# A change to a kernel

A Trainium2 kernel in Tile. Each change is traced through the code before it is run; then its result is given, and at the end why.

## The reference

~~~python
import jax
import jax.numpy as jnp
from jax import lax
import numpy as np
D_MODEL = 1024
BATCH = 1
SEQ = 256
DEPTH = 1
D_MIX = D_MODEL
D_POOL = D_MIX // 2
D_ATTN = D_MIX - D_POOL
POOL_WINDOWS = (2, 4, 8, 16)
N_POOL_GROUPS = len(POOL_WINDOWS)
POOL_GROUP_DIM = D_POOL // N_POOL_GROUPS
HEAD_DIM = 64
N_HEADS = D_ATTN // HEAD_DIM
DILATION_PAIRS = ((128, 1), (512, 4), (2048, 16))
Q_BLOCK = 128
D_PROJ_IN = D_POOL + 3 * D_ATTN
D_FF = 2816
N_MOD = 9
EPS = 1e-6
kernel_name = "hybrid_pool_dilated_attn_macaron_block"
def rmsnorm(x, g):
    xf = x.astype(jnp.float32)
    y = xf * lax.rsqrt(jnp.mean(xf * xf, axis=-1, keepdims=True) + EPS)
    return (y * g.astype(jnp.float32)).astype(x.dtype)
def modulate(n, shift, scale):
    return n * (1 + scale) + shift
def swiglu(n, w_gate, w_up, w_down):
    return (jax.nn.silu(n @ w_gate) * (n @ w_up)) @ w_down
def alibi_slopes(n_heads):
    return jnp.exp2(-8.0 * jnp.arange(1, n_heads + 1, dtype=jnp.float32) / n_heads)
def multiscale_pool(u, w_pool, pool_scale):
    B, S, C = u.shape
    uf = u.astype(jnp.float32)
    cs0 = jnp.pad(jnp.cumsum(uf, axis=1), ((0, 0), (1, 0), (0, 0)))
    t = jnp.arange(S)
    groups = []
    for g, w in enumerate(POOL_WINDOWS):
        sl = slice(g * POOL_GROUP_DIM, (g + 1) * POOL_GROUP_DIM)
        csg = cs0[..., sl]
        lower = jnp.pad(csg[:, :S + 1 - w], ((0, 0), (w - 1, 0), (0, 0)))
        count = jnp.minimum(t + 1, w).astype(jnp.float32)[None, :, None]
        mean = (csg[:, 1:] - lower) / count
        groups.append(mean - uf[..., sl])
    pooled = jnp.stack(groups, axis=2)
    y = jnp.einsum('bsgc,gcd->bsgd', pooled, w_pool.astype(jnp.float32)).reshape(B, S, C)
    return (y * pool_scale.astype(jnp.float32)).astype(u.dtype)
def dilated_attention(q, k, v):
    B, S, H, Dh = q.shape
    n_blk = S // Q_BLOCK
    slopes = alibi_slopes(H)
    scale = Dh ** -0.5
    def block(i):
        t0 = i * Q_BLOCK
        t = t0 + jnp.arange(Q_BLOCK)
        qb = lax.dynamic_slice_in_dim(q, t0, Q_BLOCK, axis=1).astype(jnp.float32) * scale
        mxs, dens, nums = [], [], []
        for window, dil in DILATION_PAIRS:
            dist = dil * jnp.arange(window // dil + 1)
            idx = t[:, None] - dist[None, :]
            valid = idx >= 0
            idx = jnp.maximum(idx, 0)
            kg = jnp.take(k, idx, axis=1).astype(jnp.float32)
            vg = jnp.take(v, idx, axis=1).astype(jnp.float32)
            s = jnp.einsum('bqhd,bqjhd->bqhj', qb, kg)
            s = s - slopes[:, None] * dist.astype(jnp.float32)[None, :]
            s = jnp.where(valid[None, :, None, :], s, -jnp.inf)
            mx = jnp.max(s, axis=-1)
            p = jnp.exp(s - mx[..., None])
            dens.append(jnp.sum(p, axis=-1))
            nums.append(jnp.einsum('bqhj,bqjhd->bqhd', p, vg))
            mxs.append(mx)
        m_all = jnp.stack(mxs)
        w_r = jnp.exp(m_all - jnp.max(m_all, axis=0))
        num = sum(w_r[r][..., None] * nums[r] for r in range(len(DILATION_PAIRS)))
        den = sum(w_r[r] * dens[r] for r in range(len(DILATION_PAIRS)))
        return (num / den[..., None]).astype(q.dtype)
    out = lax.map(block, jnp.arange(n_blk))
    return jnp.moveaxis(out, 0, 1).reshape(B, S, H, Dh)
def hybrid_mixer(n, w_in, w_pool, pool_scale, w_out):
    B, S, _ = n.shape
    z = n @ w_in
    u, q, k, v = jnp.split(z, [D_POOL, D_POOL + D_ATTN, D_POOL + 2 * D_ATTN], axis=-1)
    y_pool = multiscale_pool(u, w_pool, pool_scale)
    hs = (B, S, N_HEADS, HEAD_DIM)
    y_attn = dilated_attention(q.reshape(hs), k.reshape(hs), v.reshape(hs)).reshape(B, S, D_ATTN)
    return jnp.concatenate([y_pool, y_attn], axis=-1) @ w_out
def setup_inputs(seed: int = 0) -> dict:
    key = jax.random.key(seed)
    ks = jax.random.split(key, 20)
    f32 = jnp.float32
    L, D = DEPTH, D_MODEL
    def nrm(k, shape, fan_in, mult=1.0):
        return jax.random.normal(k, shape, f32) * (mult * fan_in ** -0.5)
    def gain(k, shape):
        return 1.0 + 0.05 * jax.random.normal(k, shape, f32)
    return {
        "x": jax.random.normal(ks[0], (BATCH, SEQ, D), f32),
        "c": jax.random.normal(ks[1], (BATCH, D), f32),
        "w_ada": nrm(ks[2], (L, D, N_MOD * D), D, 0.5),
        "b_ada": 0.02 * jax.random.normal(ks[3], (L, N_MOD * D), f32),
        "g_ffn1": gain(ks[4], (L, D)),
        "w1_gate": nrm(ks[5], (L, D, D_FF), D),
        "w1_up": nrm(ks[6], (L, D, D_FF), D),
        "w1_down": nrm(ks[7], (L, D_FF, D), D_FF),
        "g_mix": gain(ks[8], (L, D)),
        "w_in": nrm(ks[9], (L, D, D_PROJ_IN), D),
        "w_pool": nrm(ks[10], (L, N_POOL_GROUPS, POOL_GROUP_DIM, POOL_GROUP_DIM), POOL_GROUP_DIM),
        "pool_scale": gain(ks[11], (L, D_POOL)),
        "w_out": nrm(ks[12], (L, D_MIX, D), D_MIX),
        "g_ffn2": gain(ks[13], (L, D)),
        "w2_gate": nrm(ks[14], (L, D, D_FF), D),
        "w2_up": nrm(ks[15], (L, D, D_FF), D),
        "w2_down": nrm(ks[16], (L, D_FF, D), D_FF),
        "g_final": gain(ks[17], (D,)),
    }
def reference(x, c, w_ada, b_ada, g_ffn1, w1_gate, w1_up, w1_down, g_mix, w_in, w_pool,
              pool_scale, w_out, g_ffn2, w2_gate, w2_up, w2_down, g_final):
    h = x
    for l in range(DEPTH):
        mod = (jax.nn.silu(c) @ w_ada[l] + b_ada[l])[:, None, :]
        sh1, sc1, gt1, sh2, sc2, gt2, sh3, sc3, gt3 = jnp.split(mod, N_MOD, axis=-1)
        n = modulate(rmsnorm(h, g_ffn1[l]), sh1, sc1)
        h = h + 0.5 * gt1 * swiglu(n, w1_gate[l], w1_up[l], w1_down[l])
        n = modulate(rmsnorm(h, g_mix[l]), sh2, sc2)
        h = h + gt2 * hybrid_mixer(n, w_in[l], w_pool[l], pool_scale[l], w_out[l])
        n = modulate(rmsnorm(h, g_ffn2[l]), sh3, sc3)
        h = h + 0.5 * gt3 * swiglu(n, w2_gate[l], w2_up[l], w2_down[l])
    return rmsnorm(h, g_final)
_drawn_inputs = setup_inputs
def setup_inputs(seed=0):
    import zlib
    import numpy as np
    out = dict(_drawn_inputs(seed))
    spreads = {}
    factors = {'b_ada': 2.884, 'g_ffn1': 7.643, 'g_mix': 5.079, 'pool_scale': 5.448, 'g_ffn2': 7.552}
    for name, (base, spread) in spreads.items():
        noise = np.random.default_rng([zlib.crc32(name.encode()), seed]).standard_normal(out[name].shape)
        drawn = base * np.exp(spread * noise) if base else spread * noise
        out[name] = jnp.asarray(drawn.astype(out[name].dtype))
    for name, factor in factors.items():
        out[name] = (out[name] * factor).astype(out[name].dtype)
    return out
~~~

## The kernel

This version passes the check below. Lines that stand in the diff are not repeated here, as marked.

~~~python
from contextlib import ExitStack
import numpy as np
import concourse.bass as bass
import concourse.tile as tile
from concourse import mybir
from concourse.bass import ts
from concourse.masks import make_identity
from concourse._compat import with_exitstack
F32 = mybir.dt.float32
F32R = mybir.dt.float32r
AF = mybir.ActivationFunctionType
ALU = mybir.AluOpType
AX = mybir.AxisListType
P = 128
S = 256
NT = S // P
D = 1024
KD = D // P
DFF = 2816
NCH = DFF // 256
NMOD = 9
HEADS = 8
DH = 64
WINDOWS = (2, 4, 8, 16)
# ... lines 25 to 30 stand in the diff
    def both(sc, sh):
        return [("ada", (sc * KD + j, sh * KD + j)) for j in range(KD)]
    def ffn(f, first):
# ... lines 34 to 42 stand in the diff
            out.append(u)
            want = (i + 1) * len(extra) // len(main)
            out += extra[done:want]
            done = want
        return out
    order = []
# ... lines 49 to 55 stand in the diff
    order += weave(mix[:-1], third) + mix[-1:]
    order += weave(ffn(1, 0)[:-8], pairs(GT3)) + ffn(1, 0)[-8:]
    return order
def pack(inp):
    def f(name):
        return np.asarray(inp[name])
    adaT = f("w_ada")[0].T.reshape(NMOD * KD, P, D)
    gu, down = [], []
    for i in (1, 2):
        g = f(f"w{i}_gate")[0].reshape(KD, P, NCH, 256)
        u = f(f"w{i}_up")[0].reshape(KD, P, NCH, 256)
        gu.append(np.stack([g, u], axis=3))
        down.append(f(f"w{i}_down")[0].reshape(NCH, 2, P, D))
    win = f("w_in")[0].reshape(2, 4, P, 4, 512)
    wout = f("w_out")[0].reshape(4, 2, P, D)
    order = plan()
    w = np.empty((len(order), P, 2048), np.float32)
    for i, (kind, a) in enumerate(order):
        if kind == "ada":
            w[i].reshape(P, 2, D)[:] = adaT[list(a)].transpose(1, 0, 2)
        elif kind == "lead":
            w[i].reshape(P, LEAD, 2, 256)[:] = gu[a[0]][a[1], :, :LEAD]
        elif kind == "gu":
            w[i].reshape(P, 4, 2, 256)[:] = gu[a[0]][4 * a[2]:4 * a[2] + 4, :, a[1]].transpose(1, 0, 2, 3)
        elif kind == "down":
            w[i].reshape(P, 2, D)[:] = down[a[0]][a[1]].transpose(1, 0, 2)
        elif kind == "win":
            w[i].reshape(P, 4, 512)[:] = win[a[1], :, :, a[0]].transpose(1, 0, 2)
        else:
            w[i].reshape(P, 2, D)[:] = wout[a].transpose(1, 0, 2)
    vec = np.concatenate([
        f("b_ada")[0].reshape(NMOD * KD, P).T,
        f("g_ffn1")[0].reshape(KD, P).T,
        f("g_mix")[0].reshape(KD, P).T,
        f("g_ffn2")[0].reshape(KD, P).T,
        f("pool_scale")[0].reshape(4, P).T,
    ], axis=1)
    x = f("x")[0].reshape(NT, P, D).transpose(1, 0, 2).reshape(P, NT * D)
    wpool = f("w_pool")[0].transpose(1, 0, 2).reshape(P, 4 * P)
    return {
        "w": w, "vec": np.ascontiguousarray(vec), "x": np.ascontiguousarray(x),
        "c": np.ascontiguousarray(f("c")), "gf": np.ascontiguousarray(f("g_final")).reshape(1, D),
        "wpool": np.ascontiguousarray(wpool), "band": band(), "bias": bias_table(),
    }
def band():
    t = np.arange(S)
    out = np.zeros((P, 4, 2 * P + 16), np.float32)
    for g, win in enumerate(WINDOWS):
        cnt = np.minimum(t + 1, win).astype(np.float64)
        d = t[None, :] - t[:, None]
        b = np.where((d >= 0) & (d < win), 1.0 / cnt[None, :], 0.0) - (d == 0)
        out[:, g, :P + 16] = b[:P, :P + 16]
        out[:, g, P + 16:] = b[P:, P:]
    return out
def bias_table():
    d = P + np.arange(P)[:, None] - np.arange(S)[None, :]
    cnt = (d <= 128).astype(int) + (d % 4 == 0) + (d % 16 == 0)
    ok = (d >= 0) & (cnt > 0)
    out = np.empty((P, HEADS, S), np.float32)
    for h in range(HEADS):
        slope = 2.0 ** -(8.0 * (h + 1) / HEADS)
        out[:, h] = np.where(ok, np.log(np.maximum(cnt, 1)) - slope * d, -1e30)
    return out.reshape(P, HEADS * S)
@with_exitstack
def block_kernel(ctx, tc, w, vec, x, c, gf, wpool, bandd, biasd, out):
# ... lines 121 to 149 stand in the diff
        kind, a = order[i]
        raw = rawp.tile([P, 2048], F32, name=f"raw{i}", tag="raw")
        nc.sync.dma_start(raw, w[i])
        if kind == "ada":
            for s, m in enumerate(a):
# ... lines 155 to 200 stand in the diff
                a, s = acol[:, which * KD + j:which * KD + j + 1], mod[:, shm * KD + j:shm * KD + j + 1]
                if i % 2:
                    nc.scalar.activation(n32[:, i, :], pt[:, i, :], AF.Identity, bias=s, scale=a)
                else:
                    nc.vector.tensor_scalar(n32[:, i, :], pt[:, i, :], a, s, ALU.mult, ALU.add)
            split(nh[:, 4 * b:4 * b + 4, :], nl[:, 4 * b:4 * b + 4, :], n32)
        return nh, nl
    def scale_cols(which, scm, goff, lo=0, hi=KD):
        nc.vector.scalar_tensor_tensor(
# ... lines 210 to 222 stand in the diff
            tmp = work.tile([P, 512], F32, name=f"res{tag}{t}{b}", tag="t2", bufs=3)
            nc.vector.tensor_tensor(tmp, accs[b], g[:, ts(b, 512)], ALU.mult)
            hs = h[:, t * D + b * 512:t * D + b * 512 + 512]
# ... lines 226 to 233 stand in the diff
            hi, lo = want("gu", (f, ci, hf))
            for k in range(4):
# ... lines 236 to 356 stand in the diff
            hi, lo = want("win", (ci, hf))
            for k in range(4):
# ... lines 359 to 380 stand in the diff
                                       ALU.mult, ALU.add)
        mx = work.tile([P, 2], F32, name=f"mx{hd}", tag="mx", bufs=4)
        den = work.tile([P, 2], F32, name=f"den{hd}", tag="den", bufs=4)
        rec = work.tile([P, 2], F32, name=f"rec{hd}", tag="rec", bufs=4)
        for t, sl in ((0, slice(0, P)), (1, slice(P, 3 * P))):
            nc.vector.tensor_reduce(mx[:, t:t + 1], p[:, sl], axis=AX.X, op=ALU.max, negate=True)
            nc.scalar.activation(p[:, sl], p[:, sl], AF.Exp, bias=mx[:, t:t + 1], accum_out=den[:, t:t + 1])
        nc.vector.reciprocal(rec, den)
        for t, sl in ((0, slice(0, P)), (1, slice(P, 3 * P))):
            nc.vector.tensor_scalar(p[:, sl], p[:, sl], rec[:, t:t + 1], None, ALU.mult)
        probs[hd] = p
    def heads_out(hp, v, y):
# ... lines 393 to 400 stand in the diff
        ps = psp.tile([P, S], F32, name=f"yt{hp}", tag="ps")
        for e in range(2):
            hd = 2 * hp + e
            o = slice(e * DH, e * DH + DH)
            mm(ps[o, :], v[0][:, ts(hd, DH)], pts[e][:, 0:S], start=True, stop=False)
            mm(ps[o, P:S], v[1][:, ts(hd, DH)], pts[e][:, S:384], start=False, stop=True)
        for t in range(NT):
            split(y[t][0][:, 4 + hp, :], y[t][1][:, 4 + hp, :], ps[:, ts(t, P)])
    def pool_group(g, u, y):
        ps = psp.tile([P, S], F32, name=f"po{g}", tag="ps")
# ... lines 411 to 417 stand in the diff
        sc = vecs[:, PS + g:PS + g + 1]
        for t in range(NT):
            yh, yl = y[t]
            nc.scalar.activation(yh[:, g, :], p2[:, ts(t, P)], AF.Copy, scale=sc)
            nc.vector.scalar_tensor_tensor(yl[:, g, :], p2[:, ts(t, P)], sc, yh[:, g, :].bitcast(F32),
                                           ALU.mult, ALU.subtract)
# ... lines 424 to 477 stand in the diff
    ps10 = ffn_chunk(1, 1, n3, 0)
    pr10 = swiglu(1, 1, 0, ps10)
    finish2(1)
    ps01 = ffn_chunk(1, 0, n3, 1)
    pr01 = swiglu(1, 0, 1, ps01)
    acc3 = new_acc("f1")
    hid = [hidden_t(1, 0, 0, pr00), hidden_t(1, 0, 1, pr01)]
    ps11 = ffn_chunk(1, 1, n3, 1)
# ... lines 486 to 501 stand in the diff
_INS = ["w", "vec", "x", "c", "gf", "wpool", "band", "bias"]
_OUTS = [((S, D), "float32")]
def kernel(**inputs):
    import concourse.bacc as _bacc
    from concourse.bass_utils import run_bass_kernel_spmd as _run
    packed = pack(inputs)
    nc = _bacc.Bacc("TRN2", target_bir_lowering=False, num_devices=1)
    arrays, args = {}, []
    for name in _INS:
        a = np.ascontiguousarray(packed[name])
        arrays[f"in_{name}_dram"] = a
        args.append(nc.dram_tensor(f"in_{name}_dram", a.shape, mybir.dt.from_np(a.dtype), kind="ExternalInput").ap())
    for i, (shape, dtype) in enumerate(_OUTS):
        dt = mybir.dt.from_np(np.dtype(dtype))
        args.append(nc.dram_tensor(f"out_{i}_dram", shape, dt, kind="ExternalOutput").ap())
    with tile.TileContext(nc) as tc:
        block_kernel(tc, *args)
    r = _run(nc, [arrays], core_ids=[0])
    return np.asarray(r.results[0]["out_0_dram"]).reshape(1, S, D)
~~~

## The check

Each version is built for the chip and then run in the instruction-level simulator with its race detector on. The run must end, and the outputs must be finite and agree with the reference within bounds. A version can fail by a data race, a semaphore race, a deadlock, NaN or inf, wrong values, a read of memory that it has not written, or a refusal by the build. The simulator fills memory that was never written with NaN and refuses most reads of bytes that still belong to an earlier tile. Tile gives a tile its slot at its first write; tiles of one tag take their slots in the order in which the code first writes them, while other ready work may be reordered; a deadlock over slots is found when the kernel is built.

## Change 1, to the kernel above

~~~diff
--- before.py
+++ after.py
@@ -25,6 +25,10 @@
 EPS = 1e-6
 SH1, SC1, GT1, SH2, SC2, GT2, SH3, SC3, GT3 = range(NMOD)
 LEAD = 4
+HOLD = 3
+AHEAD = 5
+URGENT = 400
+SPLITS = 2
 def plan():
     def pairs(m):
         return [("ada", (m * KD + 2 * i, m * KD + 2 * i + 1)) for i in range(KD // 2)]
@@ -34,9 +38,9 @@
         units = []
         for ci in range(first, NCH):
             units += [("gu", (f, ci, 0)), ("gu", (f, ci, 1))]
-            if ci > 0:
+            if 0 < ci < NCH - HOLD + 1:
                 units.append(("down", (f, ci - 1)))
-        return units + [("down", (f, NCH - 1))]
+        return units + [("down", (f, ci)) for ci in range(NCH - HOLD, NCH)]
     def weave(main, extra):
         out, done = [], 0
         for i, u in enumerate(main):
@@ -49,7 +53,8 @@
     lead = both(SC1, SH1)
     for j in range(KD):
         order += [lead[j], ("lead", (0, j))]
-    f1 = [("down", (0, ci)) for ci in range(LEAD - 1)] + ffn(0, LEAD)
+    f1 = ffn(0, LEAD)
+    f1 = f1[:2] + [("down", (0, ci)) for ci in range(LEAD - 1)] + f1[2:]
     third = both(SC3, SH3)
     order += weave(f1, pairs(GT1) + both(SC2, SH2) + pairs(GT2))
     mix = [("win", (ci, h)) for ci in (1, 2, 3, 0) for h in range(2)] + [("wout", i) for i in range(4)]
@@ -121,29 +126,40 @@
     nc = tc.nc
     order = plan()
     const = ctx.enter_context(tc.tile_pool(name="const", bufs=1))
-    rawp = ctx.enter_context(tc.tile_pool(name="rawp", bufs=5))
-    hip = ctx.enter_context(tc.tile_pool(name="hip", bufs=4))
-    lop = ctx.enter_context(tc.tile_pool(name="lop", bufs=4))
+    rawp = ctx.enter_context(tc.tile_pool(name="rawp", bufs=4))
+    hip = ctx.enter_context(tc.tile_pool(name="hip", bufs=5))
+    lop = ctx.enter_context(tc.tile_pool(name="lop", bufs=5))
     npool = ctx.enter_context(tc.tile_pool(name="npool", bufs=3))
-    mp = ctx.enter_context(tc.tile_pool(name="mp", bufs=4))
     work = ctx.enter_context(tc.tile_pool(name="work", bufs=2))
+    dram = ctx.enter_context(tc.tile_pool(name="dram", bufs=1, space=bass.MemoryType.DRAM))
     accp = ctx.enter_context(tc.tile_pool(name="accp", bufs=4, space=bass.MemoryType.PSUM))
     psp = ctx.enter_context(tc.tile_pool(name="psp", bufs=4, space=bass.MemoryType.PSUM))
     mm = nc.tensor.matmul
-    cb = const.tile([P, D], F32, name="cb")
-    nc.sync.dma_start(cb, c.to_broadcast([P, D]))
+    urgent = lambda: tc.high_priority(offset=URGENT)
+    ffn1_pool = tc.tile_pool(name="ffn1", bufs=1, reuse_waits="tile")
+    fp = [ffn1_pool.__enter__()]
+    h = const.tile([P, NT * D], F32, name="h")
+    crow = fp[0].tile([1, D], F32, name="crow")
     vecs = const.tile([P, vec.shape[1]], F32, name="vecs")
-    nc.sync.dma_start(vecs, vec)
-    h = const.tile([P, NT * D], F32, name="h")
+    nc.sync.dma_start(h[:, 0:D], x[:, 0:D])
+    nc.scalar.dma_start(crow, c)
+    nc.sync.dma_start(h[:, D:2 * D], x[:, D:2 * D])
+    nc.scalar.dma_start(vecs, vec)
     G1, GM, G2, PS = NMOD * KD, NMOD * KD + KD, NMOD * KD + 2 * KD, NMOD * KD + 3 * KD
     mod = const.tile([P, NMOD * KD], F32, name="mod")
     acol = const.tile([P, 3 * KD], F32, name="acol")
     ident = const.tile([P, P], F32, name="ident")
     make_identity(nc, ident)
+    wide = const.tile([P, P], F32, name="wide")
+    nc.vector.tensor_scalar(wide, ident, float(D) ** 0.5, None, ALU.mult)
     mhalf = const.tile([P, 1], F32, name="mhalf")
     nc.gpsimd.memset(mhalf, -0.5)
+    ones = const.tile([1, P], F32, name="ones")
+    nc.vector.memset(ones, 1.0)
+    cb = const.tile([P, D], F32, name="cb")
     pos = [0]
     ready = {}
+    place = {u: i for i, u in enumerate(order)}
     def fetch():
         i = pos[0]
         pos[0] += 1
@@ -155,46 +171,52 @@
                 junk = work.tile([P, D], mybir.dt.bfloat16, name=f"junk{m}", tag="junk", bufs=1)
                 nc.vector.tensor_tensor_reduce(
                     junk, raw[:, ts(s, D)], cb, 1.0, vecs[:, m:m + 1], ALU.mult, ALU.add, mod[:, m:m + 1])
-            return None
+            return
         hi = hip.tile([P, 2048], F32R, name=f"hi{i}", tag="hi")
         lo = lop.tile([P, 2048], F32R, name=f"lo{i}", tag="lo")
-        nc.scalar.copy(hi, raw)
-        nc.vector.tensor_tensor(lo, raw, hi.bitcast(F32), ALU.subtract)
+        parts = 4 if i == 1 else SPLITS
+        n = 2048 // parts
+        for s in range(parts):
+            nc.scalar.copy(hi[:, ts(s, n)], raw[:, ts(s, n)])
+            nc.vector.tensor_tensor(lo[:, ts(s, n)], raw[:, ts(s, n)], hi[:, ts(s, n)].bitcast(F32), ALU.subtract)
         ready[(kind, a)] = (hi, lo)
-        return hi
     def want(kind, a):
-        while (kind, a) not in ready:
+        i = place[(kind, a)]
+        n = sum(1 for k, _ in order[i + 1:pos[0]] if k != "ada") if pos[0] > i else -1
+        while pos[0] < len(order) and n < AHEAD:
+            n += order[pos[0]][0] != "ada"
             fetch()
         return ready[(kind, a)]
     def split(hi_ap, lo_ap, src):
         nc.scalar.copy(hi_ap, src)
         nc.vector.tensor_tensor(lo_ap, src, hi_ap.bitcast(F32), ALU.subtract)
-    def rstd_of(sums, tag):
+    def scaled_ident(t, tag):
+        ss = work.tile([P, 2], F32, name=f"ss{tag}", tag="ss")
+        for b in range(2):
+            sq = work.tile([P, 512], F32, name=f"sq{tag}{b}", tag="t2", bufs=3)
+            nc.scalar.activation(sq, h[:, t * D + b * 512:t * D + b * 512 + 512], AF.Square, accum_out=ss[:, b:b + 1])
         v = work.tile([P, 1], F32, name=f"v{tag}", tag="v")
-        nc.vector.tensor_scalar(v, sums, 1.0 / D, EPS, ALU.mult, ALU.add)
+        nc.vector.tensor_scalar(v, ss[:, 0:1], ss[:, 1:2], D * EPS, ALU.add, ALU.add)
         r = work.tile([P, 1], F32, name=f"r{tag}", tag="r")
         nc.gpsimd.tensor_tensor(r, v, mhalf, ALU.pow)
         return r
-    def square_sum(t, sq, tag):
-        ss = work.tile([P, 2], F32, name=f"ss{tag}", tag="ss")
-        for b in range(2):
-            nc.scalar.activation(sq[:, ts(b, 512)], h[:, t * D + b * 512:t * D + b * 512 + 512], AF.Square,
-                                 accum_out=ss[:, b:b + 1])
-        s1 = work.tile([P, 1], F32, name=f"s1{tag}", tag="s1")
-        nc.vector.tensor_tensor(s1, ss[:, 0:1], ss[:, 1:2], ALU.add)
-        return rstd_of(s1, tag)
+    def normed_t(t, r, b, tag):
+        dg = work.tile([P, P], F32, name=f"dg{tag}{b}", tag="dg")
+        if b == 0:
+            nc.vector.tensor_scalar(dg, wide, r, None, ALU.mult)
+            normed_t.dg = dg
+        pt = psp.tile([P, 4, P], F32, name=f"xt{tag}{b}", tag="ps")
+        for i in range(4):
+            mm(pt[:, i, :], h[:, t * D + (4 * b + i) * P:t * D + (4 * b + i + 1) * P], normed_t.dg, start=True, stop=True)
+        return pt
     def new_n(tag):
         return (npool.tile([P, KD, P], F32R, name=f"nh{tag}", tag="nh"),
                 npool.tile([P, KD, P], F32R, name=f"nl{tag}", tag="nl"))
     def norm_mod(t, which, shm, tag):
-        xs = mp.tile([P, D], F32, name=f"xs{tag}", tag="m")
-        r = square_sum(t, xs, tag)
-        nc.vector.tensor_scalar(xs, h[:, ts(t, D)], r, None, ALU.mult)
+        r = scaled_ident(t, tag)
         nh, nl = new_n(tag)
         for b in range(2):
-            pt = psp.tile([P, 4, P], F32, name=f"xt{tag}{b}", tag="ps")
-            for i in range(4):
-                nc.tensor.transpose(pt[:, i, :], xs[:, ts(4 * b + i, P)], ident)
+            pt = normed_t(t, r, b, tag)
             n32 = work.tile([P, 4, P], F32, name=f"n32{tag}{b}", tag="t2", bufs=3)
             for i in range(4):
                 j = 4 * b + i
@@ -210,13 +232,14 @@
             acol[:, which * KD + lo:which * KD + hi], mod[:, scm * KD + lo:scm * KD + hi], 1.0,
             vecs[:, goff + lo:goff + hi], ALU.add, ALU.mult)
     def gate_rows(gtm, factor):
-        g = mp.tile([P, D], F32, name=f"gt{gtm}", tag="gt", bufs=1)
-        for b in range(2):
-            pt = psp.tile([P, 4, P], F32, name=f"gp{gtm}{b}", tag="ps")
-            for i in range(4):
-                j = gtm * KD + 4 * b + i
-                nc.tensor.transpose(pt[:, i, :], mod[:, j:j + 1].to_broadcast([P, P]), ident)
-            nc.scalar.activation(g[:, ts(b, 512)], pt.rearrange("p a b -> p (a b)"), AF.Copy, scale=factor)
+        pt = psp.tile([KD, P], F32, name=f"gp{gtm}", tag="ps")
+        nc.tensor.transpose(pt, mod[:, ts(gtm, KD)], ident)
+        sb = work.tile([KD, P], F32, name=f"gs{gtm}", tag="gs", bufs=1)
+        nc.scalar.activation(sb, pt, AF.Copy, scale=factor)
+        d = dram.tile([KD, P], F32, name=f"gd{gtm}", tag=f"gd{gtm}")
+        nc.scalar.dma_start(d, sb)
+        g = work.tile([P, D], F32, name=f"gt{gtm}", tag="gt", bufs=1)
+        nc.scalar.dma_start(g, d.rearrange("(o a) b -> o (a b)", o=1).to_broadcast([P, D]))
         return g
     def residual(t, accs, g, tag):
         for b in range(2):
@@ -226,8 +249,8 @@
             nc.vector.tensor_tensor(hs, hs, tmp, ALU.add)
     def gemm(ps, nh, nl, k, whi, wlo, first, last):
         mm(ps, nh[:, k, :], whi, start=first, stop=False)
-        mm(ps, nh[:, k, :], wlo, start=False, stop=False)
-        mm(ps, nl[:, k, :], whi, start=False, stop=last)
+        mm(ps, nl[:, k, :], whi, start=False, stop=False)
+        mm(ps, nh[:, k, :], wlo, start=False, stop=last)
     def ffn_chunk(f, ci, n, t):
         ps = psp.tile([P, 512], F32, name=f"gu{f}_{ci}_{t}", tag="ps")
         for hf in range(2):
@@ -236,121 +259,120 @@
                 gemm(ps, n[t][0], n[t][1], 4 * hf + k, hi[:, ts(k, 512)], lo[:, ts(k, 512)],
                      hf == 0 and k == 0, hf == 1 and k == 3)
         return ps
-    def swiglu(f, ci, t, ps):
-        sg = fp[0].tile([P, 256], F32, name=f"sg{f}_{ci}_{t}", tag="sg", bufs=2)
-        nc.scalar.activation(sg, ps[:, 0:256], AF.Silu)
-        pr = fp[0].tile([P, 256], F32, name=f"pr{f}_{ci}_{t}", tag="pr", bufs=4)
-        nc.vector.tensor_tensor(pr, sg, ps[:, 256:512], ALU.mult)
+    def swiglu(f, ci, t, ps, tag="pr", bufs=4):
+        with urgent():
+            sg = fp[0].tile([P, 256], F32, name=f"sg{f}_{ci}_{t}", tag="sg", bufs=2)
+            nc.scalar.activation(sg, ps[:, 0:256], AF.Silu)
+            pr = fp[0].tile([P, 256], F32, name=f"pr{f}_{ci}_{t}", tag=tag, bufs=bufs)
+            nc.vector.tensor_tensor(pr, sg, ps[:, 256:512], ALU.mult)
         return pr
     def hidden_t(f, ci, t, pr):
         pt = psp.tile([P, 2, P], F32, name=f"ht{f}_{ci}_{t}", tag="ps")
         for i in range(2):
             nc.tensor.transpose(pt[:, i, :], pr[:, ts(i, P)], ident)
-        hh = fp[0].tile([P, 2, P], F32R, name=f"hh{f}_{ci}_{t}", tag="hh", bufs=3)
-        hl = fp[0].tile([P, 2, P], F32R, name=f"hl{f}_{ci}_{t}", tag="hl", bufs=3)
-        split(hh, hl, pt)
+        hh = fp[0].tile([P, 2, P], F32R, name=f"hh{f}_{ci}_{t}", tag="hh", bufs=6)
+        hl = fp[0].tile([P, 2, P], F32R, name=f"hl{f}_{ci}_{t}", tag="hl", bufs=6)
+        with urgent():
+            split(hh, hl, pt)
         return hh, hl
-    def down(f, ci, t, hid, accs):
+    def down(f, ci, t, hid, accs, banks=(0, 1)):
         hi, lo = want("down", (f, ci))
         hh, hl = hid
         for k in range(2):
             first, last = ci == 0 and k == 0, ci == NCH - 1 and k == 1
-            for b in range(2):
-                mm(accs[b], hh[:, k, :], hi[:, k * D + b * 512:k * D + b * 512 + 512], start=first, stop=False)
-            for b in range(2):
-                mm(accs[b], hh[:, k, :], lo[:, k * D + b * 512:k * D + b * 512 + 512], start=False, stop=False)
-            for b in range(2):
-                mm(accs[b], hl[:, k, :], hi[:, k * D + b * 512:k * D + b * 512 + 512], start=False, stop=last)
+            for (a, ww, st, sp) in ((hh, hi, first, False), (hl, hi, False, False), (hh, lo, False, last)):
+                for b in banks:
+                    mm(accs[b], a[:, k, :], ww[:, k * D + b * 512:k * D + b * 512 + 512], start=st, stop=sp)
     def new_acc(tag):
         return [[accp.tile([P, 512], F32, name=f"acc{tag}{t}{b}", tag="acc") for b in range(2)] for t in range(NT)]
-    def ffn_rest(f, ci0, n, prev, accs, finish, pending=()):
-        for ci in range(ci0, NCH - 1):
+    def ffn_rest(f, ci0, n, prev, accs, finish):
+        hid = {}
+        for ci in range(ci0, NCH):
             ps0 = ffn_chunk(f, ci, n, 0)
             pr0 = swiglu(f, ci, 0, ps0)
-            hid = [hidden_t(f, ci - 1, t, prev[t]) for t in range(NT)] if prev else None
+            hid[ci - 1] = [hidden_t(f, ci - 1, t, prev[t]) for t in range(NT)]
             ps1 = ffn_chunk(f, ci, n, 1)
             pr1 = swiglu(f, ci, 1, ps1)
-            if hid:
+            if ci - 1 < NCH - HOLD:
                 for t in range(NT):
-                    down(f, ci - 1, t, hid[t], accs[t])
+                    down(f, ci - 1, t, hid[ci - 1][t], accs[t])
             prev = [pr0, pr1]
-        ci = NCH - 1
-        ps0 = ffn_chunk(f, ci, n, 0)
-        pr0 = swiglu(f, ci, 0, ps0)
-        hid = [hidden_t(f, ci - 1, t, prev[t]) for t in range(NT)]
-        down(f, ci - 1, 0, hid[0], accs[0])
-        hid0 = hidden_t(f, ci, 0, pr0)
-        down(f, ci, 0, hid0, accs[0])
-        ps1 = ffn_chunk(f, ci, n, 1)
-        pr1 = swiglu(f, ci, 1, ps1)
-        finish(0)
-        down(f, ci - 1, 1, hid[1], accs[1])
-        hid1 = hidden_t(f, ci, 1, pr1)
-        down(f, ci, 1, hid1, accs[1])
-    nc.scalar.activation(cb, cb, AF.Silu)
-    fetch()
-    nc.sync.dma_start(h, x)
-    xT = [mp.tile([P, 4, S], F32, name=f"xT{b}", tag="m") for b in range(2)]
+        last = range(NCH - HOLD, NCH)
+        hid[NCH - 1] = []
+        for t in range(NT):
+            for ci in last:
+                if ci == NCH - 1:
+                    hid[ci].append(hidden_t(f, ci, t, prev[t]))
+                if t == 0:
+                    down(f, ci, t, hid[ci][t], accs[t])
+            if t == 1:
+                for b in range(2):
+                    for ci in last:
+                        down(f, ci, t, hid[ci][t], accs[t], (b,))
+            if t == 0:
+                finish(0)
+    for b in range(2):
+        pc = psp.tile([P, 512], F32, name=f"pc{b}", tag="ps")
+        mm(pc, ones, crow[:, ts(b, 512)], start=True, stop=True)
+        nc.scalar.activation(cb[:, ts(b, 512)], pc, AF.Silu)
+    xT = fp[0].tile([P, KD, S], F32, name="xT")
     for t in range(NT):
-        xs = mp.tile([P, D], F32, name=f"xsx{t}", tag="m")
-        r = square_sum(t, xs, f"x{t}")
-        nc.vector.tensor_scalar(xs, h[:, ts(t, D)], r, None, ALU.mult)
+        r = scaled_ident(t, f"x{t}")
         for b in range(2):
-            pt = psp.tile([P, 4, P], F32, name=f"xt{t}{b}", tag="ps")
-            for i in range(4):
-                nc.tensor.transpose(pt[:, i, :], xs[:, ts(4 * b + i, P)], ident)
-            (nc.scalar.copy if b else nc.vector.tensor_copy)(xT[b][:, :, ts(t, P)], pt)
-    fp = [None]
-    ffn1_pool = tc.tile_pool(name="ffn1", bufs=1)
-    fp[0] = ffn1_pool.__enter__()
+            pt = normed_t(t, r, b, f"x{t}")
+            (nc.scalar.copy if b else nc.vector.tensor_copy)(xT[:, 4 * b:4 * b + 4, ts(t, P)], pt)
     n1 = [new_n(f"a{t}") for t in range(NT)]
     lead = [[(psp if t else accp).tile([P, 512], F32, name=f"ld{t}{ci}", tag="ps" if t else "acc")
              for t in range(NT)] for ci in range(LEAD)]
     for j in range(KD):
         hi, lo = want("lead", (0, j))
-        scale_cols(0, SC1, G1, j, j + 1)
-        n32 = work.tile([P, S], F32, name=f"n32a{j}", tag="t2", bufs=3)
-        nc.vector.tensor_scalar(n32, xT[j // 4][:, j % 4, :], acol[:, j:j + 1], mod[:, SH1 * KD + j:SH1 * KD + j + 1],
-                                ALU.mult, ALU.add)
-        for t in range(NT):
-            nh, nl = n1[t]
-            split(nh[:, j, :], nl[:, j, :], n32[:, ts(t, P)])
-        for t in range(NT):
-            nh, nl = n1[t]
-            for ci in range(LEAD):
-                gemm(lead[ci][t], nh, nl, j, hi[:, ts(ci, 512)], lo[:, ts(ci, 512)], j == 0, j == KD - 1)
-    prs = []
-    for ci in range(LEAD):
-        row = []
-        for t in range(NT):
-            sg = fp[0].tile([P, 256], F32, name=f"sgl{ci}{t}", tag="sg", bufs=2)
-            nc.scalar.activation(sg, lead[ci][t][:, 0:256], AF.Silu)
-            pr = fp[0].tile([P, 256], F32, name=f"prl{ci}{t}", tag="prl", bufs=8)
-            nc.vector.tensor_tensor(pr, sg, lead[ci][t][:, 256:512], ALU.mult)
-            row.append(pr)
-        prs.append(row)
-    acc = new_acc("f0")
-    for ci in range(LEAD - 1):
-        hid = [hidden_t(0, ci, t, prs[ci][t]) for t in range(NT)]
-        for t in range(NT):
-            down(0, ci, t, hid[t], acc[t])
+        with urgent():
+            scale_cols(0, SC1, G1, j, j + 1)
+            n32 = work.tile([P, S], F32, name=f"n32a{j}", tag="t2", bufs=3)
+            nc.scalar.activation(n32, xT[:, j, :], AF.Identity, bias=mod[:, SH1 * KD + j:SH1 * KD + j + 1],
+                                 scale=acol[:, j:j + 1])
+            for t in range(NT):
+                nh, nl = n1[t]
+                split(nh[:, j, :], nl[:, j, :], n32[:, ts(t, P)])
+        passes = ((0, hi), (1, hi), (0, lo))
+        items = [(ci, t) for ci in range(LEAD) for t in range(NT)]
+        if j < KD - 1:
+            steps = [(p, it) for p in range(3) for it in items]
+        else:
+            steps = [(p, it) for it in items for p in range(3)]
+        for p, (ci, t) in steps:
+            a, ww = passes[p]
+            mm(lead[ci][t], n1[t][a][:, j, :], ww[:, ts(ci, 512)], start=j == 0 and p == 0, stop=j == KD - 1 and p == 2)
+    prs = [[swiglu(0, ci, t, lead[ci][t], "prl", 8) for t in range(NT)] for ci in range(LEAD)]
     nm = {}
     def finish1(t):
-        if t == 0:
-            nm["g"] = gate_rows(GT1, 0.5)
-            scale_cols(1, SC2, GM)
-        residual(t, acc[t], nm["g"], "a")
-        nm[t] = norm_mod(t, 1, SH2, f"b{t}")
-    ffn_rest(0, LEAD, n1, prs[LEAD - 1], acc, finish1)
+        with urgent():
+            if t == 0:
+                scale_cols(1, SC2, GM)
+            residual(t, acc[t], nm["g"], "a")
+            nm[t] = norm_mod(t, 1, SH2, f"b{t}")
+    ps40 = ffn_chunk(0, LEAD, n1, 0)
+    pr40 = swiglu(0, LEAD, 0, ps40)
+    hids = [[hidden_t(0, ci, t, prs[ci][t]) for t in range(NT)] for ci in range(2)]
+    ps41 = ffn_chunk(0, LEAD, n1, 1)
+    pr41 = swiglu(0, LEAD, 1, ps41)
+    acc = new_acc("f0")
+    for ci in range(LEAD):
+        if ci > 1:
+            hids.append([hidden_t(0, ci, t, prs[ci][t]) for t in range(NT)])
+        for t in range(NT):
+            down(0, ci, t, hids[ci][t], acc[t])
+    nm["g"] = gate_rows(GT1, 0.5)
+    ffn_rest(0, LEAD + 1, n1, [pr40, pr41], acc, finish1)
     ffn1_pool.__exit__(None, None, None)
-    mix_pool = tc.tile_pool(name="mix", bufs=1)
+    mix_pool = tc.tile_pool(name="mix", bufs=1, reuse_waits="tile")
     xp = mix_pool.__enter__()
     bias = xp.tile([P, HEADS * S], F32, name="bias")
-    bands = xp.tile([P, 4, 272], F32, name="bands")
+    bands = xp.tile([P, 4, 2 * P + 16], F32, name="bands")
     wp = xp.tile([P, 4 * P], F32, name="wp")
-    nc.sync.dma_start(bias, biasd)
-    nc.sync.dma_start(bands, bandd)
-    nc.sync.dma_start(wp, wpool)
+    nc.scalar.dma_start(bias, biasd)
+    nc.scalar.dma_start(bands, bandd)
+    nc.scalar.dma_start(wp, wpool)
     def zchunk(ci, t, tag):
         ps = accp.tile([P, 512], F32, name=f"zp{ci}{t}", tag="acc")
         for hf in range(2):
@@ -359,22 +381,23 @@
                 gemm(ps, nm[t][0], nm[t][1], 4 * hf + k, hi[:, ts(k, 512)], lo[:, ts(k, 512)],
                      hf == 0 and k == 0, hf == 1 and k == 3)
         z = xp.tile([P, 512], F32, name=f"z{ci}{t}", tag=f"z{tag}", bufs=2)
-        (nc.vector.tensor_copy if t else nc.scalar.copy)(z, ps)
+        with urgent():
+            (nc.vector.tensor_copy if t else nc.scalar.copy)(z, ps)
         return z
     def heads_t(z, dst, t, tag):
         pt = psp.tile([P, 4, P], F32, name=f"qt{tag}{t}", tag="ps")
         for i in range(4):
             nc.tensor.transpose(pt[:, i, :], z[:, ts(i, P)], ident)
         (nc.vector.tensor_copy if t else nc.scalar.copy)(dst[:, :, ts(t, P)], pt)
-    qT = mp.tile([P, 4, S], F32, name="qT", tag="m")
-    kT = mp.tile([P, 4, S], F32, name="kT", tag="m")
+    qT = xp.tile([P, 4, S], F32, name="qT")
+    kT = xp.tile([P, 4, S], F32, name="kT")
     probs = {}
     def scores(hd):
         hp, o = hd // 2, (hd % 2) * DH
         ps = psp.tile([P, 384], F32, name=f"sc{hd}", tag="ps")
         mm(ps[:, 0:P], qT[o:o + DH, hp, 0:P], kT[o:o + DH, hp, 0:P], start=True, stop=True)
         mm(ps[:, P:3 * P], qT[o:o + DH, hp, P:S], kT[o:o + DH, hp, :], start=True, stop=True)
-        p = xp.tile([P, 384], F32, name=f"p{hd}", tag="p", bufs=4)
+        p = xp.tile([P, 384], F32, name=f"p{hd}", tag="p", bufs=3)
         nc.vector.scalar_tensor_tensor(p[:, 0:P], ps[:, 0:P], DH ** -0.5, bias[:, hd * S + P:hd * S + S],
                                        ALU.mult, ALU.add)
         nc.vector.scalar_tensor_tensor(p[:, P:3 * P], ps[:, P:3 * P], DH ** -0.5, bias[:, ts(hd, S)],
@@ -393,8 +416,8 @@
         pts = []
         for hd in (2 * hp, 2 * hp + 1):
             pt = psp.tile([P, 3, P], F32, name=f"pt{hd}", tag="ps")
-            for i, blk in enumerate((0, 1, 2)):
-                nc.tensor.transpose(pt[:, i, :], probs[hd][:, ts(blk, P)], ident)
+            for i in range(3):
+                nc.tensor.transpose(pt[:, i, :], probs[hd][:, ts(i, P)], ident)
             sb = xp.tile([P, 384], F32, name=f"pts{hd}", tag="pts", bufs=2)
             (nc.vector.tensor_copy if hd % 2 else nc.scalar.copy)(sb, pt.rearrange("p a b -> p (a b)"))
             pts.append(sb)
@@ -411,7 +434,7 @@
         mm(ps[:, 0:P], u[0][:, ts(g, P)], bands[:, g, 0:P], start=True, stop=True)
         mm(ps[:, P:S], u[1][:, ts(g, P)], bands[:, g, P + 16:], start=True, stop=False)
         mm(ps[:, P:P + 16], u[0][:, ts(g, P)], bands[:, g, P:P + 16], start=False, stop=True)
-        pl = xp.tile([P, S], F32, name=f"pl{g}", tag="pl", bufs=2)
+        pl = xp.tile([P, S], F32, name=f"pl{g}", tag="pl", bufs=1)
         nc.scalar.copy(pl, ps)
         p2 = psp.tile([P, S], F32, name=f"pw{g}", tag="ps")
         mm(p2, wp[:, ts(g, P)], pl, start=True, stop=True)
@@ -424,54 +447,58 @@
     q0 = zchunk(1, 0, "t")
     k0 = zchunk(2, 0, "t")
     finish1(1)
-    heads_t(q0, qT, 0, "q")
-    heads_t(k0, kT, 0, "k")
+    with urgent():
+        heads_t(q0, qT, 0, "q")
+        heads_t(k0, kT, 0, "k")
     q1 = zchunk(1, 1, "t")
     k1 = zchunk(2, 1, "t")
     v0 = zchunk(3, 0, "v")
-    heads_t(q1, qT, 1, "q")
-    heads_t(k1, kT, 1, "k")
-    for hd in range(2):
-        scores(hd)
+    with urgent():
+        heads_t(q1, qT, 1, "q")
+        heads_t(k1, kT, 1, "k")
+        for hd in range(4):
+            scores(hd)
     v1 = zchunk(3, 1, "v")
-    for hd in range(2, 4):
-        scores(hd)
     y = [new_n(f"y{t}") for t in range(NT)]
     v = (v0, v1)
     u0 = zchunk(0, 0, "u")
-    heads_out(0, v, y)
-    for hd in range(4, 6):
-        scores(hd)
+    with urgent():
+        heads_out(0, v, y)
+        for hd in range(4, 6):
+            scores(hd)
+        heads_out(1, v, y)
+        for hd in range(6, 8):
+            scores(hd)
     u1 = zchunk(0, 1, "u")
-    heads_out(1, v, y)
-    for hd in range(6, 8):
-        scores(hd)
-    for g in range(4):
-        pool_group(g, (u0, u1), y)
+    with urgent():
+        for g in range(4):
+            pool_group(g, (u0, u1), y)
     heads_out(2, v, y)
     heads_out(3, v, y)
     acc2 = new_acc("m")
-    def wout(t):
+    def wout(t, banks):
         for i in range(4):
             hi, lo = want("wout", i)
             yh, yl = y[t]
             for kk in range(2):
                 k = 2 * i + kk
-                for (a, ww, st, sp) in ((yh, hi, k == 0, False), (yh, lo, False, False), (yl, hi, False, k == KD - 1)):
-                    for b in range(2):
+                for (a, ww, st, sp) in ((yh, hi, k == 0, False), (yl, hi, False, False), (yh, lo, False, k == KD - 1)):
+                    for b in banks:
                         mm(acc2[t][b], a[:, k, :], ww[:, kk * D + b * 512:kk * D + b * 512 + 512], start=st, stop=sp)
     n3 = {}
     def finish2(t):
-        if t == 0:
-            nm["g2"] = gate_rows(GT2, 1.0)
-            scale_cols(2, SC3, G2)
-        residual(t, acc2[t], nm["g2"], "m")
-        n3[t] = norm_mod(t, 2, SH3, f"c{t}")
-    wout(0)
+        with urgent():
+            if t == 0:
+                scale_cols(2, SC3, G2)
+            residual(t, acc2[t], nm["g2"], "m")
+            n3[t] = norm_mod(t, 2, SH3, f"c{t}")
+    nm["g2"] = gate_rows(GT2, 1.0)
+    wout(0, (0, 1))
     finish2(0)
-    wout(1)
+    wout(1, (0,))
+    wout(1, (1,))
     mix_pool.__exit__(None, None, None)
-    ffn2_pool = tc.tile_pool(name="ffn2", bufs=1)
+    ffn2_pool = tc.tile_pool(name="ffn2", bufs=1, reuse_waits="tile")
     fp[0] = ffn2_pool.__enter__()
     ps00 = ffn_chunk(1, 0, n3, 0)
     pr00 = swiglu(1, 0, 0, ps00)
@@ -486,16 +513,23 @@
     pr11 = swiglu(1, 1, 1, ps11)
     for t in range(NT):
         down(1, 0, t, hid[t], acc3[t])
-    gfb = mp.tile([P, D], F32, name="gfb", tag="m")
+    gfb = fp[0].tile([P, D], F32, name="gfb")
+    nc.scalar.dma_start(gfb, gf.to_broadcast([P, D]))
+    nm["g3"] = gate_rows(GT3, 0.5)
     def finish3(t):
-        if t == 0:
-            nm["g3"] = gate_rows(GT3, 0.5)
-            nc.sync.dma_start(gfb, gf.to_broadcast([P, D]))
-        residual(t, acc3[t], nm["g3"], "f")
-        o = mp.tile([P, D], F32, name=f"o{t}", tag="m")
-        r = square_sum(t, o, f"o{t}")
-        nc.vector.scalar_tensor_tensor(o, h[:, ts(t, D)], r, gfb, ALU.mult, ALU.mult)
-        nc.sync.dma_start(out[t * P:(t + 1) * P, :], o)
+        with urgent():
+            residual(t, acc3[t], nm["g3"], "f")
+            r = scaled_ident(t, f"o{t}")
+            o = fp[0].tile([P, D], F32, name=f"o{t}", tag="o", bufs=2)
+            rr = work.tile([P, 1], F32, name=f"rr{t}", tag="rr")
+            nc.vector.tensor_scalar(rr, r, float(D) ** 0.5, None, ALU.mult)
+            for b in range(2):
+                sl = ts(b, 512)
+                nc.vector.tensor_tensor(o[:, sl], h[:, t * D + b * 512:t * D + b * 512 + 512], gfb[:, sl], ALU.mult)
+            nc.vector.tensor_scalar(o[:, 0:512], o[:, 0:512], rr, None, ALU.mult)
+            nc.sync.dma_start(out[t * P:(t + 1) * P, 0:512], o[:, 0:512])
+            nc.scalar.activation(o[:, 512:D], o[:, 512:D], AF.Copy, scale=rr)
+            nc.scalar.dma_start(out[t * P:(t + 1) * P, 512:D], o[:, 512:D])
     ffn_rest(1, 2, n3, [pr10, pr11], acc3, finish3)
     finish3(1)
     ffn2_pool.__exit__(None, None, None)
~~~

### Trace

1. The hunks in order.
- Constants: HOLD=3, AHEAD=5, URGENT, SPLITS.
- `ffn()` in the plan: the last three downs go to the end. `f1` starts with two gu units, then downs 0 to 2.
- Pools: rawp 4, hip and lop 5, `mp` removed, a DRAM pool added.
- Prologue: `crow`, `ones`, `wide`, and `cb` through PE.
- `want` fetches ahead. The conversion is split into parts.
- Norm: `scaled_ident` returns `r`, and `normed_t` uses tag "dg" and a matmul against a diagonal. `gate_rows` goes through a [KD,P] transpose and DRAM.
- gemm, down and ffn_rest: pass order, `banks`, held downs, tags hh/hl with 6 buffers.
- Lead phase, finish1 and the mix pool (p with 3 buffers, pl with 1).
- wout by bank; gate_rows(GT2) before wout.
- End: `gfb`, gate_rows(GT3) moved ahead of `ffn_rest`, and the output in halves.

2. Norm arithmetic. Does the diagonal give the same value? `v = ss0 + ss1 + D*EPS`, `r = v^-0.5`, `wide = sqrt(D)*I`, so dg holds (mean+EPS)^-0.5 on the diagonal. `mm(pt[:, i, :], h block, dg)` computes h_block.T @ dg, which is [feature, token], as the transpose gave. For b=1 a new `dg` tile is named but never written, so it takes no slot; the read goes through `normed_t.dg` from b=0. Four start=True matmuls in one bank do not accumulate, and the Trainium skill's PSUM page says first_mm clears bits and not data, so earlier blocks stay. Finish3 multiplies by `rr = r*sqrt(D)`. This place closes.

3. Look-ahead against slots. With i the wanted unit, `n` reaches 5, so units i to i+5 are written in code before i is read: six tiles on five slots. Is that a cycle? The write of i+5 waits for the release of i, and the readers of i do not need i+5. Other ready work may be reordered, so these readers proceed. Longest spans: downs 8, 9, 10 (three live), win 1 and 2 (four live), wout (four live), gu of chunks 0 and 1 in FFN 2 (four live). None exceeds five, and unit order matches use.

4. Held hidden tiles. NCH=11, so `last` is 8, 9, 10. The loop ci=5..10 makes hid 4..9, and downs run for 4..7. Hid 8 and 9 hold four hh slots, and hid 10 adds one per t: six tiles, six slots. Start falls only at ci=0, k=0; stop falls on the lo pass at ci=10, k=1, for each bank. This closes.

5. Tag "p" with 3 buffers. Scores 0 to 3 are written ahead of heads_out(0). p3 needs p0 released by transposes of heads 0, which need only p0 and a "ps" slot. sc3 holds one of four PSUM slots meanwhile, leaving three for pt0, pt1 and yt0. p7 needs p4, released by heads_out(2); sc7 holds one bank while the pool groups use the others. No cycle appears.

6. Space, in bytes per partition in the mix phase. rawp 32768, hip 40960, lop 40960, npool 24576: 139264. Const about 14976. Work about 14464 (t2 6144, gt 4096, junk 2048, dg 1024, gs 512, small ones). Mix: 8192+4352+2048+12288+4096+4096+4608+3072+1024 = 43776. The sum is 212480 against about 208 KiB. It fits, narrowly.

7. Who writes `mod` before each moved gate? `mod` is a const tile with no memset; each column m is written only by `fetch` of an "ada" unit containing m. So the fetch position at each `gate_rows` call matters.
GT1: f1 has 14 gu + 5 + 3 downs + 3 = 25 units and 16 extras. Four extras are out once (i+1)*16//25 >= 4, at i=6. The last want before `gate_rows(GT1, 0.5)` is down(0,3), index 5; look-ahead of five reaches index 10. Columns 16 to 23 are written. Closed.

8. GT2: its pairs are the last extras of f1, all placed by index 24. `gate_rows(GT2, 1.0)` follows the zchunks, whose wants are beyond f1. Columns 40 to 47 are written. SC2/SH2 at finish1(0), and SC3/SH3 at finish2(0) after all wout units with look-ahead, are present as well.

9. GT3: `ffn(1, 0)` has 22 gu + 8 downs (ci 1..8) + 3 = 33 units, and `[:-8]` leaves 25. `pairs(GT3)` has 4 entries, columns (64,65), (66,67), (68,69), (70,71). With (i+1)*4//25 they are placed after main index 6, 12, 18 and 24.
The calls before the gate want gu(0,0), gu(0,1), gu(1,0), gu(1,1), indices 0 to 3, then `down(1, 0, t, hid[t], acc3[t])`, index 4. The second call for t=1 finds n already 5 and fetches nothing. So `pos[0]` stands just after main index 9: gu(2,0), gu(2,1), down1, gu(3,0), gu(3,1) are indices 5 to 9. Only the pair after index 6 has been fetched, so only columns 64 and 65 are written.

10. Then `nm["g3"] = gate_rows(GT3, 0.5)` runs before `ffn_rest`. It issues `nc.tensor.transpose(pt, mod[:, ts(gtm, KD)], ident)`, which reads columns 64 to 71. Does anything write 66 to 71 earlier? The remaining ada pairs come from fetches inside `ffn_rest`, later in the code, so they are tracked as writes after this read, not before it. Before the change the gate was built in finish3(0), after down(1,10), when all of `order` was fetched. The look-ahead of five units does not reach index 12. No other line writes those columns.

11. The rest of the end. `gfb` is loaded by DMA before its read; `o` is written in both halves before scaling and store. `gate_rows` writes all [KD,P] of the DRAM tile before the broadcast read. These close.

12. Forecast: the transpose for GT3 reads six `mod` columns that nothing has written, on every schedule, since the dependency order fixes the read ahead of the writes. This is an unwritten read; NaN in g3 would follow from it. The space margin and slot cycles closed above, so the unwritten read is expected first.

Verdict before the run: it reads memory that it has not written, or goes out of bounds (chance of passing: 4 in 100).

### Result

The version produced NaN or inf.

~~~text
NonfiniteError: gp8_2896 has 768 nan elements, 75%
~~~

## Trying a fix

Step 9 found the unwritten columns and step 10 their reader. In "gp8_2896", 8 is GT3; 768 of 1024 elements is six of eight columns times 128, hence 75%. The repair must place all four GT3 pairs before main index 9, which keeps the gate early.

~~~diff
--- before.py
+++ after.py
@@ -60,5 +60,5 @@
     mix = [("win", (ci, h)) for ci in (1, 2, 3, 0) for h in range(2)] + [("wout", i) for i in range(4)]
     order += weave(mix[:-1], third) + mix[-1:]
-    order += weave(ffn(1, 0)[:-8], pairs(GT3)) + ffn(1, 0)[-8:]
+    order += weave(ffn(1, 0)[:8], pairs(GT3)) + ffn(1, 0)[8:]
     return order
 def pack(inp):
~~~

Over eight units, (i + 1) * 4 // 8 places the pairs after main indices 1, 3, 5 and 7; the look-ahead stops after index 9, so columns 64 to 71 are written before the gate. Both `pack` and the kernel call `plan()`, so the weights move along. The pairs take raw slots sooner but no hi or lo slot, and add no space. Wrong values or a fault in the last phase could still have been hidden. Chance of passing: 88 in 100.

The patched version passed the check.

The run confirms that placing the pairs earlier removes the unwritten read; the patched version was not run on a chip. It cures the fault and keeps the early gate, the look-ahead and the DRAM path. It gives up the even spread of the GT3 units: all four are now fetched among the first eight. "The repair must place" is too strong: calling the gate later, as in `finish3(0)`, is another place to mend.

## Why change 1 failed

The rule that decides is the code's own program order. A read placed before the write in the code gets the earlier bytes, and the later fetches are ordered after it, so no schedule supplies them. Before the change, `finish3(0)` called the gate after the last down unit had been wanted, and that protected the read whatever the plan's spacing.

A chip would be harmed too (not run). Those six columns would hold whatever lay in SBUF, and 768 of the 1024 gate values for the last residual would be wrong.

The trace in hindsight. Steps 9 and 10 decided it, and both hold. The NaN was reported in the transpose output `gp8`, the first tile of the chain (`gp8`, `gs8`, `gd8`, `gt8`) that ends in the g3 that step 12 names. Step 6 puts const at "about 14976", but the printed const tiles come to 14612 bytes per partition before padding, or 14656 with each tile rounded up to 32 bytes, so its margin was somewhat too narrow and its conclusion that the tiles fit is unchanged; the failing version reached simulation, which settles the space and slot-cycle doubts of steps 3 to 6 for the build. Step 7's finding that GT1 was already fetched stands, and the patched version passed with that gate where it was.

To carry over. When a consumer moves earlier in a kernel whose weights are fetched in a planned order, count how far the fetches have come at the new call, and compare that with the plan index of the last unit that writes each column it reads.
